# A change to a kernel

A Trainium2 kernel in Tile. Each change is traced through the code before it is run; then its result is given, and at the end why.

## The reference

~~~python
import math
import jax, jax.numpy as jnp
from jax import lax
import numpy as np
D_MODEL = 1024
BATCH = 1
SEQ = 512
DEPTH = 1
DEC_BATCH = 1
DEC_SEQ = 1024
PAST_LEN = 128
HEAD_DIM = 64
N_Q_HEADS = 8
N_KV_HEADS = 2
GROUP = N_Q_HEADS // N_KV_HEADS
ATTN_W = N_Q_HEADS * HEAD_DIM
KV_W = N_KV_HEADS * HEAD_DIM
POOL_WINDOWS = (2, 4, 8, 16)
POOL_CH = 128
POOL_W = POOL_CH * len(POOL_WINDOWS)
MIX_W = ATTN_W + POOL_W
IN_W = ATTN_W + 2 * KV_W + POOL_W
D_FF = 4 * D_MODEL
PLE_DIM = 256
GRID_W = 64
ROPE_THETA = 10000.0
ROPE_PAIRS = HEAD_DIM // 4
Q_BLOCK = 128
EPS = 1e-6
kernel_name = "hybrid_gqa_pool_encoder"
def _rmsnorm(x, g):
    xf = x.astype(jnp.float32)
    y = xf * lax.rsqrt(jnp.mean(xf * xf, axis=-1, keepdims=True) + EPS)
    return (y * g.astype(jnp.float32)).astype(x.dtype)
def _grid_angles(T):
    rows = T // GRID_W
    row = jnp.repeat(jnp.arange(rows, dtype=jnp.float32), GRID_W)
    col = jnp.tile(jnp.arange(GRID_W, dtype=jnp.float32), rows)
    inv_freq = ROPE_THETA ** (-jnp.arange(ROPE_PAIRS, dtype=jnp.float32) / ROPE_PAIRS)
    return row[:, None] * inv_freq[None, :], col[:, None] * inv_freq[None, :]
def _rope_half(x, ang):
    x1, x2 = x[..., :ROPE_PAIRS], x[..., ROPE_PAIRS:]
    c = jnp.cos(ang)[None, :, None, :]
    s = jnp.sin(ang)[None, :, None, :]
    return jnp.concatenate([x1 * c - x2 * s, x2 * c + x1 * s], axis=-1)
def _axial_rope(x, ang_row, ang_col):
    xf = x.astype(jnp.float32)
    half = HEAD_DIM // 2
    y = jnp.concatenate([_rope_half(xf[..., :half], ang_row),
                         _rope_half(xf[..., half:], ang_col)], axis=-1)
    return y.astype(x.dtype)
def _attention(q, k, v, q_g, k_g):
    B, T = q.shape[0], q.shape[1]
    ang_row, ang_col = _grid_angles(T)
    q = _axial_rope(_rmsnorm(q, q_g), ang_row, ang_col)
    k = _axial_rope(_rmsnorm(k, k_g), ang_row, ang_col)
    scale = 1.0 / math.sqrt(HEAD_DIM)
    nb = T // Q_BLOCK
    qb = q.reshape(B, nb, Q_BLOCK, N_KV_HEADS, GROUP, HEAD_DIM).transpose(1, 0, 2, 3, 4, 5)
    def block(qi):
        s = jnp.einsum('bqkgd,bskd->bkgqs', qi, k).astype(jnp.float32) * scale
        p = jax.nn.softmax(s, axis=-1).astype(v.dtype)
        return jnp.einsum('bkgqs,bskd->bqkgd', p, v)
    o = lax.map(block, qb)
    return o.transpose(1, 0, 2, 3, 4, 5).reshape(B, T, ATTN_W)
def _pool_mixer(u, w_pool, pool_scale):
    B, T, C = u.shape
    uf = u.astype(jnp.float32)
    cs = jnp.concatenate([jnp.zeros((B, 1, C), jnp.float32), jnp.cumsum(uf, axis=1)], axis=1)
    t = jnp.arange(T)
    outs = []
    for g, w in enumerate(POOL_WINDOWS):
        half = w // 2
        lo = jnp.clip(t - half, 0, T)
        hi = jnp.clip(t + half, 0, T)
        csg = cs[:, :, g * POOL_CH:(g + 1) * POOL_CH]
        win_sum = jnp.take(csg, hi, axis=1) - jnp.take(csg, lo, axis=1)
        mean = win_sum / (hi - lo).astype(jnp.float32)[None, :, None]
        outs.append(mean - uf[:, :, g * POOL_CH:(g + 1) * POOL_CH])
    d = jnp.stack(outs, axis=2).astype(u.dtype)
    y = jnp.einsum('btgc,gcd->btgd', d, w_pool).reshape(B, T, C)
    return y * pool_scale
def _layer(h, p_i, norm_mix_g, w_in, q_norm_g, k_norm_g, w_pool, pool_scale, w_out,
           norm_mlp_g, w_up, w_down, norm_ple_g, w_ple_gate, w_ple_proj):
    B, T, _ = h.shape
    a = _rmsnorm(h, norm_mix_g)
    z = a @ w_in
    q = z[..., :ATTN_W].reshape(B, T, N_Q_HEADS, HEAD_DIM)
    k = z[..., ATTN_W:ATTN_W + KV_W].reshape(B, T, N_KV_HEADS, HEAD_DIM)
    v = z[..., ATTN_W + KV_W:ATTN_W + 2 * KV_W].reshape(B, T, N_KV_HEADS, HEAD_DIM)
    u = z[..., ATTN_W + 2 * KV_W:]
    o_attn = _attention(q, k, v, q_norm_g, k_norm_g)
    o_pool = _pool_mixer(u, w_pool, pool_scale)
    h = h + jnp.concatenate([o_attn, o_pool], axis=-1) @ w_out
    m = _rmsnorm(h, norm_mlp_g)
    h = h + jnp.square(jax.nn.relu(m @ w_up)) @ w_down
    gate = jax.nn.sigmoid((_rmsnorm(h, norm_ple_g) @ w_ple_gate).astype(jnp.float32)).astype(h.dtype)
    h = h + gate * (p_i @ w_ple_proj)
    return h
def _trunk(x, p, norm_mix_g, w_in, q_norm_g, k_norm_g, w_pool, pool_scale, w_out,
           norm_mlp_g, w_up, w_down, norm_ple_g, w_ple_gate, w_ple_proj, final_norm_g):
    h = x
    for i in range(DEPTH):
        h = _layer(h, p[i], norm_mix_g[i], w_in[i], q_norm_g[i], k_norm_g[i], w_pool[i],
                   pool_scale[i], w_out[i], norm_mlp_g[i], w_up[i], w_down[i],
                   norm_ple_g[i], w_ple_gate[i], w_ple_proj[i])
    return _rmsnorm(h, final_norm_g)
def setup_inputs(seed: int = 0) -> dict:
    key = jax.random.key(seed)
    ks = jax.random.split(key, 20)
    f32 = jnp.float32
    def nrm(k, shape, scale):
        return jax.random.normal(k, shape, f32) * scale
    def gain(k, shape):
        return 1.0 + 0.05 * jax.random.normal(k, shape, f32)
    return {
        "x_prompt": nrm(ks[0], (BATCH, SEQ, D_MODEL), 1.0),
        "x_sample": nrm(ks[1], (DEC_BATCH, DEC_SEQ, D_MODEL), 1.0),
        "p_prompt": nrm(ks[2], (DEPTH, BATCH, SEQ, PLE_DIM), 1.0),
        "p_sample": nrm(ks[3], (DEPTH, DEC_BATCH, DEC_SEQ, PLE_DIM), 1.0),
        "norm_mix_g": gain(ks[4], (DEPTH, D_MODEL)),
        "w_in": nrm(ks[5], (DEPTH, D_MODEL, IN_W), D_MODEL ** -0.5),
        "q_norm_g": gain(ks[6], (DEPTH, HEAD_DIM)),
        "k_norm_g": gain(ks[7], (DEPTH, HEAD_DIM)),
        "w_pool": nrm(ks[8], (DEPTH, len(POOL_WINDOWS), POOL_CH, POOL_CH), POOL_CH ** -0.5),
        "pool_scale": gain(ks[9], (DEPTH, POOL_W)),
        "w_out": nrm(ks[10], (DEPTH, MIX_W, D_MODEL), MIX_W ** -0.5),
        "norm_mlp_g": gain(ks[11], (DEPTH, D_MODEL)),
        "w_up": nrm(ks[12], (DEPTH, D_MODEL, D_FF), D_MODEL ** -0.5),
        "w_down": nrm(ks[13], (DEPTH, D_FF, D_MODEL), D_FF ** -0.5),
        "norm_ple_g": gain(ks[14], (DEPTH, D_MODEL)),
        "w_ple_gate": nrm(ks[15], (DEPTH, D_MODEL, D_MODEL), D_MODEL ** -0.5),
        "w_ple_proj": nrm(ks[16], (DEPTH, PLE_DIM, D_MODEL), PLE_DIM ** -0.5),
        "final_norm_g": gain(ks[17], (D_MODEL,)),
    }
def reference(x_prompt, x_sample, p_prompt, p_sample, norm_mix_g, w_in, q_norm_g, k_norm_g,
              w_pool, pool_scale, w_out, norm_mlp_g, w_up, w_down, norm_ple_g, w_ple_gate,
              w_ple_proj, final_norm_g):
    y_prompt = _trunk(x_prompt, p_prompt, norm_mix_g, w_in, q_norm_g, k_norm_g, w_pool, pool_scale,
                      w_out, norm_mlp_g, w_up, w_down, norm_ple_g, w_ple_gate, w_ple_proj, final_norm_g)
    y_sample = _trunk(x_sample, p_sample, norm_mix_g, w_in, q_norm_g, k_norm_g, w_pool, pool_scale,
                      w_out, norm_mlp_g, w_up, w_down, norm_ple_g, w_ple_gate, w_ple_proj, final_norm_g)
    return (y_prompt, y_sample)
_drawn_inputs = setup_inputs
def setup_inputs(seed=0):
    import zlib
    import numpy as np
    out = dict(_drawn_inputs(seed))
    spreads = {}
    factors = {'q_norm_g': 8.0, 'k_norm_g': 8.0, 'norm_ple_g': 24.969}
    for name, (base, spread) in spreads.items():
        noise = np.random.default_rng([zlib.crc32(name.encode()), seed]).standard_normal(out[name].shape)
        drawn = base * np.exp(spread * noise) if base else spread * noise
        out[name] = __import__('jax').numpy.asarray(drawn.astype(out[name].dtype))
    for name, factor in factors.items():
        out[name] = (out[name] * factor).astype(out[name].dtype)
    return out
~~~

## The kernel

This version passes the check below. Parts that the changes do not touch are left out, as marked.

~~~python
import math
from collections import deque
from contextlib import ExitStack
import concourse.bass as bass
import concourse.tile as tile
from concourse import mybir
from concourse._compat import with_exitstack
F32 = mybir.dt.float32
F32R = mybir.dt.float32r
AF = mybir.ActivationFunctionType
ALU = mybir.AluOpType
AX = mybir.AxisListType
PSUM = bass.MemoryType.PSUM
DRAM = bass.MemoryType.DRAM
NOSYNC = mybir.DependencyInfo(mybir.DependencyClass.NoSync, mybir.DependencyReason.DATA)
P = 128
D = 1024
KD = D // P
EPS = 1e-6
NQ, NKV, HD = 8, 2, 64
NH = NQ + NKV
# ... lines 22 to 25 left out
NF = 32
CH = 512
# ... lines 28 to 30 left out
def encoder_layer(ctx, tc, xT, xn, xr, pT, w1, w2, w_pool, w_out, w_up, w_down, w_gate, w_proj,
# ... lines 32 to 34 left out
    ve, sc, gp, sy = nc.vector, nc.scalar, nc.gpsimd, nc.sync
# ... lines 36 to 42 left out
    def load(dst, src):
        ins = sy.dma_start(dst, src).ins
        if last_pe[0] is not None:
            tc.add_manual_dep(ins, last_pe[0].name, NOSYNC, reason="not before its turn")
    def as32(ap):
        return ap.bitcast(F32)
    def flat(ap):
        return as32(ap).rearrange("p a b -> p (a b)" if len(ap.shape) == 3 else "p a b c -> p (a b c)")
    const = ctx.enter_context(tc.tile_pool(name="const", bufs=1))
    small = ctx.enter_context(tc.tile_pool(name="small", bufs=4))
    slots = ctx.enter_context(tc.tile_pool(name="slots", bufs=NSLOT))
    dram = ctx.enter_context(tc.tile_pool(name="dram", bufs=1, space=DRAM))
# ... lines 55 to 57 left out
    def slot(shape, dt, name):
        n = math.prod(shape[1:])
        full = slots.tile([P, SLOT], dt, tag="s", name=name)
        v = full[:, 0:n]
        if len(shape) == 3:
            v = v.rearrange("p (a b) -> p a b", a=shape[1])
        elif len(shape) == 4:
            v = v.rearrange("p (a b c) -> p a b c", a=shape[1], b=shape[2])
        return v
    def tp_ps(name):
        return pst.tile([P, CH], F32, tag="tp", name=name)
    def psum_tags(side="left", **tags):
        pool = tc.alloc_tile_pool(name="ps_" + "_".join(tags), bufs=1, space=PSUM, side=side, reuse_waits="tile")
        def get(tag, name):
            return pool.tile([P, tags[tag][0] * CH], F32, tag=tag, name=name, bufs=tags[tag][1])
# ... lines 73 to 80 left out
    def three(a, b):
        return ((a[0], b[0]), (a[0], b[1]), (a[1], b[0]))
# ... lines 83 to 86 left out
    def load_x(t, parts=(slice(0, KD),)):
        raw = slot([P, KD, P], F32, f"xt{t}")
# ... lines 89 to 91 left out
    def split_x(t, raw, part=slice(0, KD)):
        if part.start == 0:
            xt[t] = [slot([P, KD, P], F32R, f"x{t}_{i}") for i in range(2)]
        hi, lo = (x[:, part] for x in xt[t])
# ... lines 96 to 103 left out
        sc.activation(nat, nat, AF.Square, scale=1.0 / math.sqrt(D), accum_out=ss)
# ... lines 105 to 108 left out
    def load_w(k):
        raw = slot([P, D], F32, f"w1r{k}")
# ... lines 111 to 158 left out
    gple_sb = const.tile([P, KD], F32, name="gple_sb")
    load(gple_sb, g_ple)
    gmlp_sb = const.tile([P, KD], F32, name="gmlp_sb")
# ... lines 162 to 166 left out
    gp.tensor_scalar(ones_sb, as32(ones_sb), 1.0, 1.0, op0=ALU.mult, op1=ALU.mult)
# ... lines 168 to 174 left out
    for nm, g in (("q", q_g), ("k", k_g)):
# ... lines 176 to 190 left out
    def mm_k(t, k):
# ... lines 192 to 194 left out
        hi = [(i, j, 0) for j in range(3) for i in range(2)] if k == 0 and t < 2 else [(i, j, 0) for i in range(2) for j in range(3)]
        lo = [(0, j, 1) for j in range(3)]
        for i, j, w_ in (hi[:3] + lo + hi[3:] if k else hi + lo):
# ... lines 198 to 231 left out
        ve.tensor_tensor(a, qz, qz, op=ALU.mult)
        hs = small.tile([P, NH], F32, tag="hs", name=f"hs{t}", bufs=2)
        ve.tensor_reduce(hs, a, axis=AX.X, op=ALU.add)
# ... lines 235 to 237 left out
        for _ in rotary_steps(t):
# ... lines 239 to 241 left out
        ve.tensor_tensor(qz, qz, hr.unsqueeze(2).to_broadcast([P, NH, HD]), op=ALU.mult)
# ... lines 243 to 271 left out
    def turn_qk(t):
        c, b = t // 4, t % 4
        _, qd, kd, _ = ev.pop(t)
# ... lines 275 to 283 left out
        for e, (h, _) in enumerate(swap):
# ... lines 285 to 288 left out
        ve.tensor_tensor(kl, kpv, as32(kh), op=ALU.subtract)
# ... lines 290 to 294 left out
    def pool_window(c, g):
# ... lines 296 to 300 left out
        lo, hi, h = 1, W_, 1
        e.tensor_tensor(cur[:, lo:hi], src[:, lo - 1:hi - 1], src[:, lo:hi], op=ALU.add)
        yield
        while 2 * h < w:
            lo, hi = lo + h, hi - h
# ... lines 306 to 308 left out
        for at, x, here in ((PAD, 0, c != 2), (PAD + CH - h, PAD, c != 1)):
# ... lines 310 to 330 left out
        py = tp_ps(f"py{c}{g}")
        for i, (w_, d_) in enumerate(three([w[:, g, :] for w in wp], [dhl[:, 0], dhl[:, 1]])):
# ... lines 333 to 341 left out
    fill = deque()
    WO = {}
    hT = {}
# ... lines 345 to 348 left out
        raw, WO[k] = WO[k], [slot([P, D], F32R, f"wo{k}_{i}") for i in range(2)]
        sc.copy(WO[k][0], raw)
        e.tensor_tensor(WO[k][1], raw, as32(WO[k][0]), op=ALU.subtract)
    class Unit:
        def __init__(self, s, t, g):
# ... lines 354 to 357 left out
            self.sums = small.tile([P, 4, 2], F32, tag="sums", name=f"sums{self.id}", bufs=3)
# ... lines 359 to 361 left out
        def score(self, j, tag="s"):
            hq, nch = self.g * 4 + j, self.nc
            S = ps(tag, f"S{self.id}{j}") if tag == "s" else tp_ps(f"S{self.id}{j}")
# ... lines 365 to 368 left out
            nm = small.tile([P, 1], F32, tag="nm", name=f"nm{self.id}{j}")
            ve.tensor_reduce(nm, S[:, :nch * CH], axis=AX.X, op=ALU.max, negate=True)
            self.S[j] = S, nm
        def soften(self, j):
            S, nm = self.S.pop(j)
# ... lines 374 to 394 left out
        def split(self, kt):
            tp, self.pt[kt] = self.pt[kt], slot([P, 2, CH], F32R, f"pt{self.id}{kt}")
            sc.copy(self.pt[kt][:, 0], tp)
            ve.tensor_tensor(self.pt[kt][:, 1], tp, as32(self.pt[kt][:, 0]), op=ALU.subtract)
        def weigh(self, kt):
            if kt == 0:
                self.o = acc_ps("acc", f"o{self.id}")
            last = kt == self.n - 1
            v, pt = vs[self.t0 // 4 + kt // 4][:, kt % 4, self.g, :], self.pt.pop(kt)
# ... lines 404 to 406 left out
        def finish(self):
            g, o = self.g, self.o
            ob = slot([P, D], F32, f"ob{self.id}")
            oc = ob[:, 512:768].rearrange("p (i t) -> p i t", i=2)
            sc.copy(ob[0:HD, 0:512], o[HD:P])
# ... lines 412 to 414 left out
            if self.s == 0:
                en = gp
                o2 = slot([P, CH], F32, f"oc{self.id}")
                sc.copy(o2[0:HD], o[0:HD])
                ov = o2.rearrange("p (i e t) -> p i e t", i=2, e=2)
            for e in range(2):
                en.tensor_tensor(oc[e * HD:(e + 1) * HD], ov[0:HD, :, e, :], obv[0:HD, :, e, :], op=ALU.add)
            self.oc = oc
        def join(self):
            g, oc, (p, b) = self.g, self.oc, divmod(self.t, 2)
            if p not in cat:
                cat[p] = [slot([P, 4, 2 * P], F32R, f"cat{p}_{i}") for i in range(2)]
            ch, cl = (x[:, 2 * g:2 * g + 2, b * P:(b + 1) * P] for x in cat[p])
            sc.copy(ch, oc)
            gp.tensor_tensor(cl, oc, as32(ch), op=ALU.subtract)
            if g == NKV - 1 and b == 1:
                ready.extend(heads_out(p))
    prompt, busy, ending = [True], [True], [False]
    cat, yb, ready = {}, {}, []
    chores = deque()
    def wait(n):
        for _ in range(n):
            yield
    def step(n=1):
        while n and chores:
            try:
                next(chores[0])
                n -= 1
            except StopIteration:
                chores.popleft()
    def rsqrt_rows(parts, w, name):
        n = w // P
        ss = tp_ps(f"ss{name}")
        for b in range(n):
            for i, part in enumerate(parts):
                pe.matmul(ss[:, b:b + 1], part[:, b * P:(b + 1) * P], as32(ones_sb[:, 0:1]),
                          start=i == 0, stop=i == len(parts) - 1)
        r = small.tile([P, 4], F32, tag="rs", name=f"rs{name}", bufs=2)
# ... lines 453 to 463 stand in the diff
        gp.tensor_scalar(rh[:, 0, :n], r[:, :n], 1.0, 1.0, op0=ALU.mult, op1=ALU.mult)
        gp.tensor_tensor(rh[:, 1, :n], r[:, :n], as32(rh[:, 0, :n]), op=ALU.subtract)
        dg = slot([P, 2, w], F32R, f"dg{name}")
        for i in range(2):
# ... lines 468 to 473 stand in the diff
    bcs = {}
    w_d = [dram.tile([P, CH], F32, name=f"w_d{c}") for c in range(3)]
    def lagged(pairs):
        late = None
        for first, second in pairs:
            first()
            if late:
                late()
            late = second
            yield
        late()
    def halves():
        return [slice(0, 1), slice(1, 2)] if busy[0] else [slice(0, 2)]
    def squares(c, nm, out, e):
        acc = slot([P, 2, CH], F32, f"sq{nm}{c}")
        hs = halves()
        for h in hs:
            sc.activation(acc[:, h], hT[c][0][:, h], AF.Square)
        yield
        def pairs():
            for a in range(1, 4):
                sq = slot([P, 2, CH], F32, f"sq{nm}{c}{a}")
                for h in hs:
                    yield (lambda a=a, h=h, sq=sq: sc.activation(sq[:, h], hT[c][a][:, h], AF.Square),
                           lambda h=h, sq=sq: e.tensor_tensor(acc[:, h], acc[:, h], sq[:, h], op=ALU.add))
# ... lines 499 to 555 stand in the diff
    def raise_h(c, e=ve):
        for a in range(4):
            e.tensor_tensor(hT[c][a], hT[c][a], ws[c].unsqueeze(1).to_broadcast([P, 2, CH]), op=ALU.mult)
            yield
    def invert(c):
        for b in range(4):
# ... lines 562 to 567 stand in the diff
            yield
    def stat_g(c, e):
# ... lines 570 to 582 stand in the diff
            load(flat(yb[c][g]), yT_d[c][g])
    h_d = {c: [dram.tile([P, 2, CH], F32, name=f"h_d{c}_{a}") for a in range(4)] for c in range(3)}
    away = set()
    def spill(c):
        for a in range(4):
            sy.dma_start(h_d[c][a], hT[c][a])
        away.add(c)
        yield
    def load_h(c, a, src=None):
        hT.setdefault(c, {})[a] = slot([P, 2, CH], F32, f"h{c}{a}")
        load(hT[c][a], xr[c, a] if src is None else src)
        if src is not None:
            away.discard(c)
    def pool_out(c):
        st = {}
        def piece(d, q):
            def go():
                h = hT[c][d // 2][:, d % 2]
                if q == 0:
                    st[d] = (ps if prompt[0] else acc_ps)("pp" if prompt[0] else "acc", f"pp{c}{d}")
                    if d % 2 == 0 and d < KD - 2:
                        load_h(c, d // 2 + 1)
                for g in (2 * q, 2 * q + 1):
                    ws = [w[:, d * P:(d + 1) * P] for w in WO[4 + g]]
                    for i, (w_, y_) in enumerate(three(ws, [yb[c][g][:, 0], yb[c][g][:, 1]])):
                        pe.matmul(st[d], w_, y_, start=g == 0 and i == 0, stop=g == 3 and i == 2)
                if q == 1:
                    ve.tensor_tensor(h, st[d], h, op=ALU.add)
                    if c == 2 and d % 2:
                        sy.dma_start(h_d[c][d // 2], hT[c][d // 2])
                        away.add(c)
            return go
        return [piece(d, q) for d in range(KD) for q in range(2)]
    def heads_out(p):
        c, sl = p // 2, slice(p % 2 * 2 * P, (p % 2 + 1) * 2 * P)
        def piece(d):
            def go():
                assert c not in away
                h = hT[c][d // 2][:, d % 2, sl]
                po = (ps("pp", f"po{p}{d}") if prompt[0] else ps("s", f"po{p}{d}") if ending[0] and (p == 4 or d % 2)
                      else acc_ps("acc", f"po{p}{d}"))[:, 0:2 * P]
                for k in range(4):
                    ws = [w[:, d * P:(d + 1) * P] for w in WO[k]]
                    for i, (w_, x_) in enumerate(three(ws, [x[:, k, :] for x in cat[p]])):
# ... lines 627 to 633 stand in the diff
        def __init__(self, c, g):
            self.c, self.g, self.id = c, g, f"{c}_{g}"
            self.w = {}
        def load_up(self):
            self.raw = [slot([P, D], F32, f"wur{self.id}{i}") for i in range(2)]
            for i in range(2):
                load(self.raw[i], w_up[2 * self.g + i])
        def load_down(self):
            self.dr = [slot([P, D], F32, f"wdr{self.id}{i}") for i in range(2)]
            for i in range(2):
                load(self.dr[i], w_down[(2 * self.g + i) * P:(2 * self.g + i + 1) * P, :])
        def feed(self):
            def split(i, x):
                t = self.w[i] = slot([P, 2, CH], F32R, f"w{self.id}_{i}")
                sc.copy(t[:, 0], x)
                gp.tensor_tensor(t[:, 1], x, as32(t[:, 0]), op=ALU.subtract)
            (a11, a12), (a21, a22) = ((r[:, 0:CH], r[:, CH:D]) for r in self.raw)
            s = [slot([P, 2, CH], F32, f"ws{self.id}{i}") for i in range(2)]
            s1, s2, s3, s4 = s[0][:, 0], s[0][:, 1], s[1][:, 0], s[1][:, 1]
            split(1, a11)
            ve.tensor_tensor(s1, a21, a22, op=ALU.add)
            yield
            ve.tensor_tensor(s2, s1, a11, op=ALU.subtract)
# ... lines 657 to 661 left out
            ve.tensor_tensor(s3, a11, a21, op=ALU.subtract)
            yield
            split(7, s3)
            ve.tensor_tensor(s4, a12, s2, op=ALU.subtract)
            yield
            split(3, s4)
            yield
            split(4, a22)
            yield
        def split_down(self):
            self.wd = [[slot([P, D], F32R, f"wd{self.id}{i}{j}") for j in range(2)] for i in range(2)]
            for i in range(2):
                for h in (slice(0, CH), slice(CH, D)):
                    hi, lo = (x[:, h] for x in self.wd[i])
                    sc.copy(hi, self.dr[i][:, h])
# ... lines 677 to 683 stand in the diff
                    pe.matmul(out, w_, m_, start=fresh and k == 0 and j == 0, stop=k == 3 and j == 2,
                              skip_group_check=not fresh)
        def down(self, a):
            pd = ps("d", f"pd{self.id}{a}")
            for e in range(2):
                d = 2 * a + e
                for f in range(2):
                    ws_ = [w[:, d * P:(d + 1) * P] for w in self.wd[f]]
                    for i, (w_, x_) in enumerate(three(ws_, [self.r[f][:, 0], self.r[f][:, 1]])):
                        pe.matmul(pd[:, e * CH:(e + 1) * CH], w_, x_, start=f == 0 and i == 0, stop=f == 1 and i == 2)
            h = hT[self.c][a]
            ve.tensor_tensor(h, pd.rearrange("p (a b) -> p a b", a=2), h, op=ALU.add)
        def run(self, between, after):
            A, B = slice(0, HF), slice(HF, CH)
            u = slot([P, 4, HF], F32, f"u{self.id}")
# ... lines 699 to 702 left out
            def bank(tag, nm):
                return (tp_ps(f"{nm}{self.id}") if tag == "tp" else ps(tag, f"{nm}{self.id}"))[:, 0:HF]
            x = bank("tp", "px")
            self.product(1, x)
            sc.copy(t, x)
# ... lines 708 to 711 left out
            ve.tensor_tensor(u2, y, t, op=ALU.add)
            after(6)
            self.product(2, x, False)
            sc.activation(c1[:, A], x, AF.Relu)
# ... lines 716 to 719 left out
            ve.tensor_tensor(u4, z, u2, op=ALU.add)
# ... lines 721 to 723 left out
            ve.tensor_tensor(c2[:, B], q, u4, op=ALU.add)
# ... lines 725 to 727 left out
            ve.tensor_tensor(c1[:, B], z, u2, op=ALU.add)
            sc.activation(c1[:, B], c1[:, B], AF.Relu)
            sc.activation(self.r[0][:, 0], c1, AF.Square)
            sc.activation(c1, c1, AF.Square)
            after(3)
            self.product(4, q, False)
            ve.tensor_tensor(c2[:, A], q, u2, op=ALU.add)
            sc.activation(c2, c2, AF.Relu)
            sc.activation(self.r[1][:, 0], c2, AF.Square)
            sc.activation(c2, c2, AF.Square)
# ... lines 738 to 741 left out
    NG = NF // 2
    pairs = [Pair(c, g) for c in range(3) for g in range(NG)]
# ... lines 744 to 749 left out
    feeding = stream()
    unit = Unit(0, 0, 0)
    first = {(10, 6): [lambda: load_q(0)],
# ... lines 753 to 773 left out
    gp.tensor_tensor(wp[1], wpr, as32(wp[0]), op=ALU.subtract)
    nxt = load_x(3), load_xn(3)
    rotary(0)
    for t in range(2, NT):
        if t % 4 == 0:
            start_chunk(t // 4)
        for k in range(KD):
# ... lines 781 to 797 left out
            if k == 2 and t in (4, 9):
                windows.extend(pool_window(t // 9, g) for g in range(4))
            clock[0] += 1
            if k == 4 and products and products[0][0] <= clock[0] - 6:
                pool_product(*products.pop(0)[1:])
            if k > 1 or t > 5:
                pool_step()
            for go in first.get((t, k), ()):
                go()
        evac(t, 0 if t < 4 else 1)
    if products:
        pool_product(*products.pop(0)[1:])
    ps_free()
    acc_ps, acc_free = psum_tags("right", acc=(1, 2))
    ps, ps_free = psum_tags(s=(1, 2), pp=(1, 2))
# ... lines 813 to 818 left out
    for i in range(5):
        extras[6 + i] = lambda: next(last_rotary, None)
    extras[8] = also(lambda: turn_qk(NT - 2), extras[8])
    pools = [pool_out(c) for c in range(3)]
    for c in range(2):
        pools[c][11] = also(pools[c][11], lambda c=c: load_pool(c + 1), lambda c=c: load_h(c + 1, 0))
    def wo_in(k):
        if k:
            split_wo(k - 1, (ve, gp)[k % 2])
# ... lines 828 to 831 left out
    fill.extend(pools[0] + pools[1] + pools[2] + [lambda: wo_in(4)])
    windows.extend(pool_window(2, g) for g in range(4))
    turning, lag, done = [], [], []
    cur, last = unit, (unit, 1)
    fill.popleft()()
    for at in range(2, 4 * len(units) + 6):
        idx, j = divmod(at, 4)
        if j == 0:
            cur = Unit(*units[idx]) if idx < len(units) else None
            if cur and cur.g == 0 and cur.t + 1 < NT:
                load_q(cur.t + 1)
        ending[0] = at > 4 * len(units)
        if at == first_sample:
            prompt[0] = False
            ps_free()
            ps, ps_free = psum_tags(s=(2, 2))
# ... lines 848 to 856 stand in the diff
        joining = done
        if last:
            last[0].soften(last[1])
        fresh = turning.pop(0) if turning else []
        if cur:
            cur.score(j)
        if last:
            last[0].norm(last[1])
            if last[1] == 3:
                n = last[0].n
                turning += [[(last[0], kt) for kt in range(i * n // 4, (i + 1) * n // 4)] for i in range(4)]
        filled = bool(fill) and at >= 3
# ... lines 869 to 878 left out
        n = 0 if at < 3 else 2 - at % 2 if at < first_sample else 1
        took = n and bool(fill)
        for _ in range(n):
            if fill and (len(fill) > 10 or at < 84 or at >= 4 * len(units)):
                fill.popleft()()
        fill.extend(ready)
        ready.clear()
        lag = fresh
        last = (cur, j) if cur else None
        if at in extras:
            extras[at]()
        if at > 3:
            clock[0] += 1
            if products and products[0][0] < clock[0]:
                pool_product(*products.pop(0)[1:])
# ... lines 894 to 900 stand in the diff
        un_.join()
    fill.extend(ready)
    busy[0] = False
    def steps_of(*acts):
# ... lines 905 to 933 stand in the diff
    def split_p(k):
        raw, WP[k] = WP[k], [slot([P, D], F32R, f"wpj{k}_{i}") for i in range(2)]
        sc.copy(WP[k][0], raw)
        gp.tensor_tensor(WP[k][1], raw, as32(WP[k][0]), op=ALU.subtract)
# ... lines 938 to 983 stand in the diff
            if before:
                before.down(i)
            if i == 1 and n + 1 < len(pairs):
                pairs[n + 1].load_down()
# ... lines 988 to 1017 stand in the diff
    ps, ps_free = psum_tags(g=(1, 6))
    def gate(c, o, w, d, sq):
        cols, tok = slice(d * P, (d + 1) * P), slice(o, o + w)
        a, e = divmod(d, 2)
        pj = ps("g", f"pj{c}{o}{d}")[:, :w]
        for k in range(2):
            ws = [x[:, cols] for x in WP[k]]
            for i, (w_, x_) in enumerate(three(ws, [x[:, k, tok] for x in gin[c, "p"]])):
                pe.matmul(pj, w_, x_, start=k == 0 and i == 0, stop=k == 1 and i == 2)
# ... lines 1027 to 1044 stand in the diff
        sc.activation(s, s, AF.Sigmoid)
        ve.tensor_tensor(s, pj, s, op=ALU.mult)
        ve.tensor_tensor(h, h, s, op=ALU.add)
        sc.activation(s, h, AF.Square)
        if o:
            sc.activation(h, h, AF.Copy, scale=gfin_sb[:, d:d + 1])
        if d == 0 or o and d == KD - 1:
            sq.append(s)
        else:
            gp.tensor_tensor(sq[0], sq[0], s, op=ALU.add)
    def finish(c, o, w, sq):
        tok = slice(o, o + w)
        if not o:
            yield from wait((3, 2, 3)[c])
        bc = yield from rsqrt_rows(sq, w, f"f{c}{o}")
        if o:
            for a, part in ((0, slice(0, 1)), (0, slice(1, 2)), (1, slice(0, 2)), (2, slice(0, 2)), (3, slice(0, 2))):
                h = hT[c][a][:, part, tok]
                ve.tensor_tensor(h, h, bc.unsqueeze(1).to_broadcast([P, part.stop - part.start, w]), op=ALU.mult)
                sy.dma_start(y_out[c, a][:, part, tok], h)
            return
        r = slot([P, w], F32, f"fr{c}{o}")
        sc.copy(r, bc)
        for a in range(4):
            for e in range(2):
                h = hT[c][a][:, e, tok]
# ... lines 1071 to 1092 stand in the diff
    ps_free()
_OUTS = [((3, 4, P, 2, CH), "float32")]
def _unlayout(y):
    y = y.transpose(0, 4, 1, 3, 2).reshape(1, NT * P, D)
    return y[:, :512], y[:, 512:]
def _layout(inputs):
    import numpy as np
    f = {k: np.asarray(v) for k, v in inputs.items()}
    x = np.concatenate([f["x_prompt"][0], f["x_sample"][0]], 0)
    p = np.concatenate([f["p_prompt"][0, 0], f["p_sample"][0, 0]], 0)
# ... lines 1103 to 1106 left out
    cols = np.concatenate([h_ * HD + perm for h_ in range(NH)] + [np.arange(NH * HD, 1280)])
    w = w[:, cols].reshape(KD, P, 1280)
# ... lines 1109 to 1117 left out
    for g, win in enumerate(WINDOWS):
        half = win // 2
        for i in range(half):
            edge[g, i] = np.float32(win) / np.float32(i + half)
            edge[g, PAD + i] = np.float32(win) / np.float32(win - i)
    edge = np.broadcast_to(edge, (P, 4, 2 * PAD))
    return {
# ... lines 1125 to 1129 left out
        "w_up": f["w_up"][0].reshape(KD, P, NF, P).transpose(2, 1, 0, 3).reshape(NF, P, D),
        "w_down": f["w_down"][0], "w_gate": f["w_ple_gate"][0], "w_proj": f["w_ple_proj"][0],
        "g_mix": f["norm_mix_g"][0].reshape(KD, P).T, "g_ple": f["norm_ple_g"][0].reshape(KD, P).T,
        "g_mlp": f["norm_mlp_g"][0].reshape(KD, P).T, "g_fin": f["final_norm_g"].reshape(KD, P).T,
        "q_g": rows(f["q_norm_g"][0][perm]), "k_g": rows(f["k_norm_g"][0][perm]),
        "p_scale": f["pool_scale"][0].reshape(4, P).T,
        "cs": cs, "edge": edge, "ident": np.eye(P, dtype=np.float32),
    }
def kernel(**inputs):
# ... lines 1139 to 1141 left out
    from concourse import mybir as _mybir
    from concourse.bass_utils import run_bass_kernel_spmd as _run
    nc = _bacc.Bacc("TRN2", target_bir_lowering=False, num_devices=1)
    arrays, args = {}, []
    for name, a in _layout(inputs).items():
        a = _np.ascontiguousarray(a)
        arrays[f"in_{name}_dram"] = a
        args.append(nc.dram_tensor(f"in_{name}_dram", a.shape, _mybir.dt.from_np(a.dtype), kind="ExternalInput").ap())
    for i, (shape, dtype) in enumerate(_OUTS):
        dt = _mybir.dt.from_np(_np.dtype(dtype))
        args.append(nc.dram_tensor(f"out_{i}_dram", shape, dt, kind="ExternalOutput").ap())
# ... lines 1153 to 1156 left out
~~~

## The check

Each version is built for the chip and then run in the instruction-level simulator with its race detector on. The run must end, and the outputs must be finite and agree with the reference within bounds. A version can fail by a data race, a semaphore race, a deadlock, NaN or inf, wrong values, a read of memory that it has not written, or a refusal by the build. The simulator fills memory that was never written with NaN and refuses most reads of bytes that still belong to an earlier tile. Tile gives a tile its slot at its first write; tiles of one tag take their slots in the order in which the code first writes them, while other ready work may be reordered; a deadlock over slots is found when the kernel is built.

## Change 1, to the kernel above

~~~diff
--- before.py
+++ after.py
@@ -453,11 +453,11 @@
         ve.tensor_scalar(r[:, :n], ss[:, :n], 1.0 / D, EPS, op0=ALU.mult, op1=ALU.add)
         gp.tensor_tensor(r[:, :n], r[:, :n], mhalf[:, :n], op=ALU.pow)
         spread = [P, n, P]
-        bc = tp_ps(f"bc{name}")
         if len(parts) > 1:
             dg = slot([P, w], F32, f"dg{name}")
             ve.tensor_tensor(dg.rearrange("p (a b) -> p a b", a=n), id_sb.unsqueeze(1).to_broadcast(spread),
                              r[:, :n].unsqueeze(2).to_broadcast(spread), op=ALU.mult)
+            bc = tp_ps(f"bc{name}")
             pe.matmul(bc[:, :w], as32(ones_sb), dg, start=True, stop=True)
             return bc[:, :w]
         rh = small.tile([P, 2, 4], F32R, tag="rh", name=f"rh{name}", bufs=2)
@@ -468,6 +468,7 @@
             ve.tensor_tensor(dg[:, i].rearrange("p (a b) -> p a b", a=n), id_sb.unsqueeze(1).to_broadcast(spread),
                              as32(rh[:, i, :n]).unsqueeze(2).to_broadcast(spread), op=ALU.mult)
         yield from wait(6 if name == "f20" else 3)
+        bc = tp_ps(f"bc{name}")
         for i in range(2):
             pe.matmul(bc[:, :w], ones_sb, dg[:, i], start=i == 0, stop=i == 1)
         return bc[:, :w]
@@ -499,57 +500,58 @@
         yield from lagged(pairs())
         e.tensor_tensor(acc[:, 0], acc[:, 0], acc[:, 1], op=ALU.add)
         out.append(acc)
-    def load_m(c):
-        mraw[c] = [slot([P, 2, CH], F32, f"m{c}_{a}") for a in range(4)]
-        for a in range(4):
-            load(mraw[c][a], h_d[c][a])
-    def operands(c):
-        m = mraw.pop(c)
+    def make_m(c, et, el):
         A, B = slice(0, HF), slice(HF, CH)
-        MO[c], T, steps = {}, {}, {i: [] for i in range(8)}
-        def quarter(half, tok):
-            return [m[2 * half + b][:, :, tok] for b in range(2)]
-        def scale(a, h):
-            sc.activation(m[a][:, h], m[a][:, h], AF.Copy, scale=gmlp_sb[:, 2 * a + h:2 * a + h + 1])
-        def minus(nm, x, y, b):
-            if nm not in T:
-                t = slot([P, 4, HF], F32, f"t{nm}{c}")
-                T[nm] = [t[:, 0:2], t[:, 2:4]]
-            ve.tensor_tensor(T[nm][b], x()[b], y()[b], op=ALU.subtract)
-        def high(i, x, b):
-            if i not in MO[c]:
-                MO[c][i] = [slot([P, 4, HF], F32R, f"mo{c}_{i}{j}") for j in range(2)]
-            sc.copy(MO[c][i][0][:, 2 * b:2 * b + 2], x()[b])
-        def low_(i, x, b):
-            hi, lo = (t[:, 2 * b:2 * b + 2] for t in MO[c][i])
-            (gp, ve)[b].tensor_tensor(lo, x()[b], as32(hi), op=ALU.subtract)
-        steps[0] = [lambda a=a, h=h: scale(a, h) for a in (0, 1, 2, 3) for h in range(2)]
-        b11, b12, b21, b22 = (lambda: quarter(0, A)), (lambda: quarter(0, B)), (lambda: quarter(1, A)), (lambda: quarter(1, B))
-        t = [lambda i=i: T[i] for i in range(5)]
-        sums = {6: ((1, b12, b11), (2, b22, t[1])), 7: ((3, b22, b12),), 4: ((4, b21, t[2]),)}
-        for i, x in ((1, b11), (6, t[2]), (2, b21), (5, t[1]), (7, t[3]), (3, b22), (4, t[4])):
-            for nm, p, q in sums.get(i, ()):
-                steps[i] += [lambda nm=nm, p=p, q=q, b=b: minus(nm, p, q, b) for b in range(2)]
-            for b in range(2):
-                steps[i] += [lambda i=i, x=x, b=b: high(i, x, b)]
-            for b in range(2):
-                steps[i] += [lambda i=i, x=x, b=b: low_(i, x, b)]
-        return steps
-    def mean_square(c, e=ve):
-        out = []
-        yield from squares(c, "m", out, e)
-        acc = out[0]
-        yield from wait(1)
+        acc = slot([P, 2, CH], F32, f"sqm{c}")
+        def squares_of(b, m):
+            for i in range(2):
+                sq = slot([P, 2, CH], F32, f"sqm{c}{b}{i}")
+                for h in range(2):
+                    out = sq[:, h] if b + i + h else acc[:, 0]
+                    yield ((lambda i=i, h=h, out=out: sc.activation(out, m[i][:, h], AF.Square)),
+                           (lambda out=out, first=b + i + h == 0: None if first else
+                            et.tensor_tensor(acc[:, 0], acc[:, 0], out, op=ALU.add)))
+        for b in range(2):
+            m = [slot([P, 2, CH], F32, f"m{c}_{2 * i + b}") for i in range(2)]
+            for i in range(2):
+                load(m[i], h_d[c][2 * i + b])
+            yield
+            yield from lagged(squares_of(b, m))
+            for i in range(2):
+                for h in range(2):
+                    k = 2 * (2 * i + b) + h
+                    sc.activation(m[i][:, h], m[i][:, h], AF.Copy, scale=gmlp_sb[:, k:k + 1])
+                yield
+            tt = [slot([P, 2, 2, HF], F32, f"t{c}_{b}{i}") for i in range(2)]
+            t1, t2, t3, t4 = (tt[i // 2][:, i % 2] for i in range(4))
+            b11, b12, b21, b22 = m[0][:, :, A], m[0][:, :, B], m[1][:, :, A], m[1][:, :, B]
+            for o, x, y in ((t1, b12, b11), (t2, b22, t1), (t3, b22, b12), (t4, b21, t2)):
+                et.tensor_tensor(o, x, y, op=ALU.subtract)
+                yield
+            def pairs():
+                for i, x in ((1, b11), (6, t2), (2, b21), (5, t1), (7, t3), (3, b22), (4, t4)):
+                    out = slot([P, 2, 2, HF], F32R, f"mm{c}_{i}{b}")
+                    def low_part(i=i, x=x, out=out):
+                        el.tensor_tensor(out[:, 1], x, as32(out[:, 0]), op=ALU.subtract)
+                        for j in range(2):
+                            sy.dma_start(mo_d[c][i][j][:, 2 * b:2 * b + 2], as32(out[:, j]))
+                        if c == 0 and b:
+                            load_mo(0, i)
+                    yield (lambda x=x, out=out: sc.copy(out[:, 0], x)), low_part
+            yield from lagged(pairs())
         sh = slot([P, 2, CH], F32R, f"sh{c}")
         sc.copy(sh[:, 0], acc[:, 0])
-        gp.tensor_tensor(sh[:, 1], acc[:, 0], as32(sh[:, 0]), op=ALU.subtract)
-        yield from wait(3)
+        el.tensor_tensor(sh[:, 1], acc[:, 0], as32(sh[:, 0]), op=ALU.subtract)
+        yield from wait(2)
         bc = tp_ps(f"w{c}")
         for i in range(2):
             pe.matmul(bc, ones_sb, sh[:, i], start=i == 0, stop=i == 1)
-        ve.tensor_scalar(acc[:, 0], bc, 1.0 / D, EPS, op0=ALU.mult, op1=ALU.add)
-        sy.dma_start(w_d[c], acc[:, 0])
-        yield
+        ve.tensor_scalar(acc[:, 1], bc, 1.0 / D, EPS, op0=ALU.mult, op1=ALU.add)
+        sy.dma_start(w_d[c], acc[:, 1])
+    def load_mo(c, i):
+        MO[c, i] = [slot([P, 4, HF], F32R, f"mo{c}_{i}{j}") for j in range(2)]
+        for j in range(2):
+            load(as32(MO[c, i][j]), mo_d[c][i][j])
     def load_ms(c):
         ws[c] = slot([P, CH], F32, f"w{c}")
         load(ws[c], w_d[c])
@@ -562,6 +564,7 @@
             w = ws[c][:, b * P:(b + 1) * P]
             ve.reciprocal(w, w)
             yield
+        sy.dma_start(w_d[c], ws[c])
     def lower_h(c, e):
         for a in range(4):
             e.tensor_tensor(hT[c][a], hT[c][a], ws[c].unsqueeze(1).to_broadcast([P, 2, CH]), op=ALU.mult)
@@ -570,13 +573,16 @@
         out = []
         yield from squares(c, "g", out, e)
         yield from wait((3, 2, 3)[c])
-        acc = out[0]
-        bc = yield from rsqrt_rows([acc[:, 0]], CH, f"g{c}")
-        sc.copy(acc[:, 1], bc)
-        bcs[c] = acc[:, 1]
-        yield
-    mraw, MO, ws = {}, {}, {}
+        bc = yield from rsqrt_rows([out.pop()[:, 0]], CH, f"g{c}")
+        if c != 1:
+            bcs["t"] = slot([P, 2, CH], F32, f"bcs{c}")
+        sc.copy(bcs["t"][:, c % 2], bc)
+        bcs[c] = bcs["t"][:, c % 2]
+        yield
+    MO, ws = {}, {}
     HF = CH // 2
+    ORDER = (1, 6, 2, 5, 7, 3, 4)
+    mo_d = [{i: [dram.tile([P, 4, HF], F32, name=f"mo_d{c}_{i}{j}") for j in range(2)] for i in ORDER} for c in range(3)]
     def load_pool(c):
         yb[c] = [slot([P, 2, CH], F32R, f"yb{c}{g}") for g in range(4)]
         for g in range(4):
@@ -627,7 +633,9 @@
                         pe.matmul(po, w_, x_, start=k == 0 and i == 0, stop=k == 3 and i == 2)
                 ve.tensor_tensor(h, po, h, op=ALU.add)
                 if d == KD - 1 and p % 2:
-                    chores.extend((mean_square(c, gp), spill(c)))
+                    chores.append(spill(c))
+                    if c == 0:
+                        chores.append(make_m(0, gp, gp))
             return go
         return [piece(d) for d in range(KD)]
     class Pair:
@@ -677,7 +685,7 @@
                     (gp, ve)[i].tensor_tensor(lo, self.dr[i][:, h], as32(hi), op=ALU.subtract)
                     yield
         def product(self, i, out, fresh=True):
-            w, m = self.w.pop(i), MO[self.c][i]
+            w, m = self.w.pop(i), MO[self.c, i]
             for k in range(4):
                 ws_ = [w[:, j, k * P:(k + 1) * P] for j in range(2)]
                 for j, (w_, m_) in enumerate(three(ws_, [x[:, k, :] for x in m])):
@@ -848,9 +856,7 @@
         if at == 82:
             for a in range(4):
                 load_h(2, a, h_d[2][a])
-        if at == 96:
-            load_m(0)
-        if at == 97:
+        if at == 94:
             pairs[0].load_up()
         for un_ in done:
             un_.finish()
@@ -894,7 +900,7 @@
             pool_step()
             if at < first_sample:
                 pool_step()
-            if took or at < 84 and at % 2:
+            if took or at > 54 or at % 2:
                 step()
     for un_ in done:
         un_.finish()
@@ -905,29 +911,28 @@
         for act in acts:
             act()
             yield
-    made = operands(0)
-    made = [act for i in (0, 1, 6, 2, 5, 7, 3, 4) for act in made[i]]
-    chores.append(steps_of(*[lambda i=i: [act() for act in made[i:i + 2]] for i in range(0, len(made), 2)]))
     while fill:
         fill.popleft()()
         step(2)
-    for _ in range(4):
-        next(feeding)
-        step(2)
-    while chores:
-        step()
+        if len(fill) % 2 == 0 and len(fill) < 8:
+            next(feeding)
     ps_free()
     acc_free()
     ps, ps_free = psum_tags(d=(2, 2), u=(1, 2))
     WG, WP, gin = {}, {}, {}
-    def load_g(k):
-        WG[k] = slot([P, D], F32, f"wgr{k}")
-        load(WG[k], w_gate[k * P:(k + 1) * P, :])
-    def split_g(k):
-        raw, WG[k] = WG[k], [slot([P, D], F32R, f"wg{k}_{i}") for i in range(2)]
-        g = gple_sb[:, k:k + 1]
-        sc.activation(WG[k][0], raw, AF.Copy, scale=g)
-        ve.scalar_tensor_tensor(WG[k][1], raw, g, as32(WG[k][0]), op0=ALU.mult, op1=ALU.subtract)
+    def load_g(q, j):
+        WG["r", q, j] = slot([P, 4, 2 * P], F32, f"wgr{q}{j}")
+        load(WG["r", q, j], w_gate[j * CH:(j + 1) * CH, q * 2 * P:(q + 1) * 2 * P].rearrange("(k p) d -> p k d", p=P))
+    def split_g(d, e):
+        if d not in WG:
+            WG[d] = [slot([P, KD, P], F32R, f"wg{d}_{i}") for i in range(2)]
+        for j in range(2):
+            raw = WG["r", d // 2, j][:, :, d % 2 * P:(d % 2 + 1) * P]
+            hi, lo = (x[:, 4 * j:4 * j + 4] for x in WG[d])
+            sc.copy(hi, raw)
+            yield
+            e.tensor_tensor(lo, raw, as32(hi), op=ALU.subtract)
+            yield
     def load_p(k):
         WP[k] = slot([P, D], F32, f"wpr{k}")
         load(WP[k], w_proj[k * P:(k + 1) * P, :])
@@ -938,46 +943,66 @@
     def load_pp(c):
         gin[c, "r"] = slot([P, 2, CH], F32, f"pr{c}")
         load(gin[c, "r"], pT[c])
-    def gate_in(c, e, n=4):
-        if (c, "r") in gin:
-            raw = gin.pop((c, "r"))
-            gin[c, "h"] = []
-            pp = gin[c, "p"] = [slot([P, 2, CH], F32R, f"pp{c}_{i}") for i in range(2)]
-            sc.copy(pp[0], raw)
-            e.tensor_tensor(pp[1], raw, as32(pp[0]), op=ALU.subtract)
-            yield
-        hl = gin[c, "h"]
-        for a in range(len(hl), len(hl) + n):
-            hl.append([slot([P, 2, CH], F32R, f"hg{c}{a}_{i}") for i in range(2)])
-            sc.copy(hl[a][0], hT[c][a])
-            e.tensor_tensor(hl[a][1], hT[c][a], as32(hl[a][0]), op=ALU.subtract)
-            yield
+    def split_pp(c, e):
+        raw = gin.pop((c, "r"))
+        pp = gin[c, "p"] = [slot([P, 2, CH], F32R, f"pp{c}_{i}") for i in range(2)]
+        sc.copy(pp[0], raw)
+        e.tensor_tensor(pp[1], raw, as32(pp[0]), op=ALU.subtract)
+    def gate_in(c, a):
+        hl = [slot([P, 2, CH], F32R, f"hg{c}{a}_{i}") for i in range(2)]
+        for h in range(2):
+            g = gple_sb[:, 2 * a + h:2 * a + h + 1]
+            sc.activation(hl[0][:, h], hT[c][a][:, h], AF.Copy, scale=g)
+            ve.scalar_tensor_tensor(hl[1][:, h], hT[c][a][:, h], g, as32(hl[0][:, h]), op0=ALU.mult, op1=ALU.subtract)
+        gin[c, a] = hl
     def store_h(c):
         for a in range(4):
             sy.dma_start(hl_d[c][a], hT[c][a])
         yield
     hl_d = [[dram.tile([P, 2, CH], F32, name=f"hl_d{c}_{a}") for a in range(4)] for c in range(2)]
-    last_pair = pairs[-1]
+    def put_in(c):
+        for a in range(4):
+            gate_in(c, a)
+            for i in range(2):
+                sy.dma_start(hg_d[a][i], flat(gin[c, a][i]))
+            del gin[c, a]
+            yield
+    hg_d = [[dram.tile([P, D], F32, name=f"hg_d{a}{i}") for i in range(2)] for a in range(4)]
+    def load_in(c, a):
+        gin[c, a] = [slot([P, 2, CH], F32R, f"hg{c}{a}_{i}") for i in range(2)]
+        for i in range(2):
+            load(flat(gin[c, a][i]), hg_d[a][i])
+    def first_weights():
+        for j in range(2):
+            load_g(0, j)
+        load_p(0), load_p(1), load_pp(0)
+        yield
+        for d in range(2):
+            yield from split_g(d, (gp, ve)[d])
+        split_p(0)
+        yield
+        split_p(1)
+        yield
+        split_pp(0, ve)
     before = None
     for n, pair in enumerate(pairs):
         c, g = pair.c, pair.g
-        made = {}
+        raising = None
         if g == 0:
             for a in range(4):
                 load_h(c, a, h_d[c][a])
             load_ms(c)
-            chores.append(raise_h(c))
-        if g == 1 and c:
-            load_ms(c - 1)
-        if g == NG - 1 and c < 2:
-            made = operands(c + 1)
-        if g == NG - 2 and c < 2:
-            load_m(c + 1)
-        if pair is last_pair:
-            load_p(0), load_p(1), load_g(0)
-            for a in range(4):
-                load_h(0, a, hl_d[0][a])
-        elif n == 0:
+            raising = raise_h(c)
+        if g == 1:
+            chores.append(invert(c))
+            if c:
+                load_ms(c - 1)
+                chores.extend((lower_h(c - 1, ve), stat_g(c - 1, ve), store_h(c - 1)))
+            if c == 1:
+                chores.append(put_in(0))
+            if c < 2:
+                chores.append(make_m(c + 1, ve, gp))
+        if n == 0:
             pair.load_down()
         splits = pair.split_down()
         def between(i):
@@ -988,30 +1013,27 @@
         def after(i):
             next(feeding, None)
             next(splits, None)
-            if i == 1:
-                for act in made.get(0, ()):
-                    act()
-            for act in made.get(i, ()):
-                act()
+            if raising and i != 6:
+                next(raising, None)
+            if g == NG - 1 and c < 2:
+                load_mo(c + 1, i)
+            if n == len(pairs) - 1:
+                if i == 1:
+                    chores.append(first_weights())
+                if i in (5, 7, 3, 4):
+                    load_in(0, (5, 7, 3, 4).index(i))
             step()
         pair.run(between, after)
         for _ in splits:
             pass
-        if g == 0:
-            while chores:
-                step()
-        if g == 1 and c:
-            chores.extend((invert(c - 1), lower_h(c - 1, ve), stat_g(c - 1, ve), store_h(c - 1)))
+        for _ in raising or ():
+            pass
         before = pair
-    chores.append(steps_of(lambda: split_p(0), lambda: split_p(1), lambda: split_g(0)))
-    for k in range(1, KD):
-        load_g(k)
-    load_pp(0)
-    late = gate_in(0, gp)
-    chores.append(steps_of(*[lambda: next(late) for _ in range(5)], *[lambda k=k: split_g(k) for k in range(1, KD)]))
+    for a in range(4):
+        load_h(0, a, hl_d[0][a])
     for a in range(4):
         before.down(a)
-        step(4)
+        step(2)
     while chores:
         step()
     ps_free()
@@ -1027,18 +1049,24 @@
         step()
         pg = ps("g", f"pg{c}{o}{d}")[:, :w]
         hooks = () if c == 1 and d == KD - 1 or c == 2 and o == 0 else (2, 5) if c == 1 else (3,)
+        if c == 0 and d % 2 == 0 and d < KD - 2:
+            for j in range(2):
+                load_g(d // 2 + 1, j)
+        splits = split_g(d + 2, (gp, ve)[d % 2]) if c == 0 and d < KD - 2 else iter(())
         for k in range(KD):
-            ws = [x[:, cols] for x in WG[k]]
-            for i, (w_, x_) in enumerate(three(ws, [x[:, k % 2, tok] for x in gin[c, "h"][k // 2]])):
+            ws = [x[:, k, :] for x in WG[d]]
+            for i, (w_, x_) in enumerate(three(ws, [x[:, k % 2, tok] for x in gin[c, k // 2]])):
                 pe.matmul(pg, w_, x_, start=k == 0 and i == 0, stop=k == KD - 1 and i == 2)
             if k in hooks:
                 step()
+            if k % 2 == 0:
+                next(splits, None)
+            elif c < 2 and d == KD - 1:
+                del gin[c, k // 2]
+                gate_in(c + 1, k // 2)
         if d == 0:
             while c not in bcs:
                 step()
-        if d == KD - 1 and c < 2 and o == 0:
-            for _ in coming.pop():
-                pass
         s = slot([P, w], F32, f"s{c}{o}{d}")
         h = hT[c][a][:, e, tok]
         ve.tensor_tensor(s, pg, bcs[c][:, tok], op=ALU.mult)
@@ -1071,22 +1099,21 @@
                 ve.scalar_tensor_tensor(h, h, gfin_sb[:, 2 * a + e:2 * a + e + 1], r, op0=ALU.mult, op1=ALU.mult)
             sy.dma_start(y_out[c, a][:, :, tok], hT[c][a][:, :, tok])
             yield
-    coming = []
     groups = ((0, 0, CH), (1, 0, CH), (2, 0, CH // 2), (2, CH // 2, CH // 2))
     for c, o, w in groups:
         sq = []
         for d in range(KD):
+            if c == 0 and d == 0:
+                load_ms(2)
+                chores.extend((lower_h(2, ve), stat_g(2, ve)))
             if d == 4 and c < 2:
                 load_pp(c + 1)
-                coming.append(gate_in(c + 1, ve))
+            if c == 0 and d == 4:
+                for a in range(4):
+                    load_h(1, a, hl_d[1][a])
+            if c < 2 and d == KD - 1:
+                split_pp(c + 1, ve)
             gate(c, o, w, d, sq)
-            if c == 1 and d in (5, 6):
-                next(coming[-1])
-        if c == 0:
-            load_ms(2)
-            for a in range(4):
-                load_h(1, a, hl_d[1][a])
-            chores.extend((invert(2), lower_h(2, ve), stat_g(2, ve)))
         chores.append(finish(c, o, w, sq))
     while chores:
         step()
~~~

### Trace

1. The hunks, in order.
 - `rsqrt_rows`: `bc` (PSUM tag `tp`) is requested later.
 - `load_m`, `operands`, `mean_square` become `make_m`, `load_mo`; new DRAM `mo_d`; `MO` is keyed `(c, i)`.
 - `invert` stores `ws[c]` to `w_d[c]`.
 - `stat_g` puts two broadcasts in one slot, `bcs["t"]`.
 - `heads_out` queues `spill(c)`, plus `make_m(0)` for chunk 0.
 - The attention loop drops `load_m(0)`, moves `load_up` to 94 and steps chores more often.
 - The tail feeds inside the fill loop; the chore drain goes.
 - The gate weights become column blocks, `gple` moves onto h, and `put_in`/`load_in` use `hg_d`.
 - The pair loop reschedules chores; the gate loop splits weights and inputs as it goes.

2. `bc` moved. A tile takes its slot at its first write, and both matmuls that write `bc` are where they were. The move changes no first-write order.

3. `make_m` values. For b=0, `m` holds h_d[0] and h_d[2]; for b=1, h_d[1] and h_d[3]. The old `quarter(half)[b]` took `m[2*half+b]`, so b11 = `m[0][:, :, A]` and b21 = `m[1][:, :, A]` agree. t1..t4 are b12-b11, b22-t1, b22-b12, b21-t2, the same four. The scale index `2 * (2 * i + b) + h` equals the old `2*a+h`. Squares are traced before the in-place scale, so they read raw h.

4. Does the sum of squares lose a part? The first square goes straight to `acc[:, 0]`; the other seven [P,512] squares are added there. That is 8×128 = 1024 features. `acc[:, 1]` is written by `ve.tensor_scalar` before its DMA reads it. The unused `sq[:, 0]` of the first tile is never read.

5. Closures. `low_part` uses `b` freely, but `yield from lagged(pairs())` ends, with its last `late()`, before `b` changes. Each `out` is [P,2,2,HF], 1024 elements; `out[:, j]` is [P,2,HF] and fits `mo_d[c][i][j][:, 2*b:2*b+2]`. GpSimd touches SBUF only; the one PSUM reader is `ve`.

6. `mo_d` before its reads. For c=0 `load_mo(0, i)` follows the b=1 store in the same function, and b=0 was stored earlier. DRAM tiles carry tracked dependencies, so the load waits for the stores' completion, which same-queue issue alone would not give per the Trainium skill's page on DMA bandwidth and descriptors. For c+1, `make_m` is queued at g=1: about 1+4+2+4+7 = 18 steps per b, 38 in all. With invert, lower_h, stat_g, store_h and put_in ahead of it the sum is near 70. Pairs g=1 to 14 give at least 14×7 = 98 steps. It is finished before g=15.

7. Is `make_m(0)` finished before `product(1, x)` looks up `MO[0, 1]`? The old drain is gone. Fill serves 43 pieces over at=3..31, then one each; about 48 pool pieces and 16 head pieces put the last piece of p=1 near at 52. From there nearly every trip steps, up to at=101: near 50 steps against 39. The tail adds two per piece. The margin holds, though left-out lines hold part of the fill list.

8. `spill(1)` and `spill(2)` stand behind it in the FIFO. `make_m(1)` and `make_m(2)` queue later still, so `h_d` is written first. `load_h(2, ...)` at 82 reads what `pool_out` stored. The assertion `c not in away` still holds, since spill is appended only at the last piece.

9. `w_d`. The chunk's mean square is stored by `make_m`, loaded at g=0, read by `raise_h`, which is run out before g=1, and only then inverted in place and stored. `load_ms(c - 1)` one chunk later reads the inverse, and `lower_h` multiplies by it. For c=2 `load_ms(2)` follows `while chores: step()`. No second inversion remains.

10. The raise against the down-projection: `before.down(i)` in pair (c,0) writes hT[c-1]; hT[c] receives its first down in pair (c,1), after `for _ in raising or ()`. Correct.

11. Gate weights. `load_g(q, j)` brings rows j*512.. and columns q*256.. as [P,4,256]; `split_g(d)` takes its 128-column half into `WG[d][:, 4j:4j+4]`. `x[:, k, :]` is then row block k, column block d. `split_g(d+2)` yields four times and k=0,2,4,6 advances it four times, each time doing one operation, so it completes. At d=0,2,4 blocks q=1,2,3 are loaded before use. `gple` leaves the weights and enters `gate_in` once, through both hi and lo, so the product is unchanged.

12. Gate inputs. At d=7, k=1 deletes `gin[c, 0]` after its k=0,1 matmuls and makes `gin[c+1, 0]`; k=7 ends with index 3. hT[1] was reloaded at c=0, d=4. hT[2] must already be lowered: two steps per d finish `lower_h(2)` by d=1. `flat(...)` makes [P,1024] for `hg_d` [P,D]. `bcs[0]` and `bcs[1]` are disjoint halves of one tile.

13. Slots at the gate, c=0, d=5, when `WG[7]` is written: WG 16, raw 2, WP 4, hT 12, gin 8+2, pr 1, broadcasts 1, the `acc` of `stat_g(2)` 1, sq 1 = 48. The old code at c=0, d=7 held WG 16, WP 4, hT 12, hg 8, pp 2+2, pr 1, broadcasts 2, sq 1 = 48 as well. No growth here.

14. Slots in the attention loop. From about at 83 to 90, `load_mo(0, i)` claims 14 slots while hT[1] (4) waits for `spill(1)`, hT[2] holds 4, WO 8 and cat 2. These alone are 32, without keys, values and probabilities. First writes go in code order, so a shortage here could close a cycle with later probability tiles. `NSLOT` and the attention allocations are left out, so no total can be formed; this stays a risk and not a finding.

15. Weighing. No printed line gives a wrong value, unordered access or unwritten read. The riskiest new access is the `mo_d` round trip, closed by tracked DRAM stores preceding `load_mo`. The slot pressure of step 14 is the main remaining doubt, and would show as a deadlock at build. The forecast is a pass.

Verdict before the run: it passes the check (chance of passing: 66 in 100).

### Result

The version passed the check. It also gave the right result on a Trainium2 chip.

## Why change 1 passed

A near version produced NaN or inf:

~~~text
NonfiniteError: mo_d0_10_262 has 65536 nan elements, 50%
~~~

From that version to this one (the hunks that bear on the fault; 2 others are left out):

~~~diff
--- before.py
+++ after.py
@@ -526,25 +536,21 @@
                         for j in range(2):
                             sy.dma_start(mo_d[c][i][j][:, 2 * b:2 * b + 2], as32(out[:, j]))
+                        if c == 0 and b:
+                            load_mo(0, i)
                     yield (lambda x=x, out=out: sc.copy(out[:, 0], x)), low_part
             yield from lagged(pairs())
+        sh = slot([P, 2, CH], F32R, f"sh{c}")
+        sc.copy(sh[:, 0], acc[:, 0])
+        el.tensor_tensor(sh[:, 1], acc[:, 0], as32(sh[:, 0]), op=ALU.subtract)
+        yield from wait(2)
+        bc = tp_ps(f"w{c}")
+        for i in range(2):
+            pe.matmul(bc, ones_sb, sh[:, i], start=i == 0, stop=i == 1)
+        ve.tensor_scalar(acc[:, 1], bc, 1.0 / D, EPS, op0=ALU.mult, op1=ALU.add)
+        sy.dma_start(w_d[c], acc[:, 1])
     def load_mo(c, i):
         MO[c, i] = [slot([P, 4, HF], F32R, f"mo{c}_{i}{j}") for j in range(2)]
         for j in range(2):
             load(as32(MO[c, i][j]), mo_d[c][i][j])
-    def mean_square(c, e=ve):
-        out = []
-        yield from squares(c, "m", out, e)
-        acc = out[0]
-        yield from wait(1)
-        sh = slot([P, 2, CH], F32R, f"sh{c}")
-        sc.copy(sh[:, 0], acc[:, 0])
-        gp.tensor_tensor(sh[:, 1], acc[:, 0], as32(sh[:, 0]), op=ALU.subtract)
-        yield from wait(3)
-        bc = tp_ps(f"w{c}")
-        for i in range(2):
-            pe.matmul(bc, ones_sb, sh[:, i], start=i == 0, stop=i == 1)
-        ve.tensor_scalar(acc[:, 0], bc, 1.0 / D, EPS, op0=ALU.mult, op1=ALU.add)
-        sy.dma_start(w_d[c], acc[:, 0])
-        yield
     def load_ms(c):
         ws[c] = slot([P, CH], F32, f"w{c}")
@@ -628,5 +634,5 @@
                 ve.tensor_tensor(h, po, h, op=ALU.add)
                 if d == KD - 1 and p % 2:
-                    chores.extend((mean_square(c, gp), spill(c)))
+                    chores.append(spill(c))
                     if c == 0:
                         chores.append(make_m(0, gp, gp))
@@ -853,6 +859,4 @@
         if at == 94:
             pairs[0].load_up()
-        if at >= 95 and at < 102:
-            load_mo(0, ORDER[at - 95])
         for un_ in done:
             un_.finish()
@@ -897,5 +901,5 @@
             if at < first_sample:
                 pool_step()
-            if took or at < 84 and at % 2:
+            if took or at > 54 or at % 2:
                 step()
     for un_ in done:
~~~

The easiest place to break is the new DRAM round trip. Each `mo_d` tile is [P, 4, HF] = 128·4·256 = 131072 elements and is filled in two halves: `sy.dma_start(mo_d[c][i][j][:, 2 * b:2 * b + 2], as32(out[:, j]))` for b=0 and b=1. `make_m(0)` is a chore that moves only when `step()` runs.

The near version read the tiles by loop position, `if at >= 95 and at < 102:` with `load_mo(0, ORDER[at - 95])`. It also queued `mean_square` ahead of `make_m(0)` and stepped on the rarer `took or at < 84 and at % 2`. Its message names `mo_d0_10`, which is c=0, i=1, j=0, belonging to the first operand that is loaded. 65536 NaN elements are exactly one half, likely b=1.

The deciding rule is program order: dependencies are recorded as instructions are issued in code, so a load issued before a store cannot wait for it. Tile's tracking supports this, and the 50% fits.

This version issues `load_mo(0, i)` under `if c == 0 and b:`, directly after the b=1 stores in `low_part`, so pacing cannot put the load first. The loads for c+1 stay tied to `g == NG - 1`. They rest on about 98 `after` steps against roughly 70 queued.

The trace in hindsight. The forecast was right. Step 6 decided it: it names the `mo_d` stores before `load_mo(0, i)`, which is the place where the near version failed. Recounted: `make_m` yields 18 per b and 38 in all; pairs 1 to 14 give 98 `after` steps; the squares make 8·128 = 1024 features. Step 7's margin rests partly on left-out lines for `fill` and `first_sample`. Step 13 only compares two counts, so it needs no `NSLOT`; the unseen `NSLOT` matters to step 14. Step 14 left slot pressure open; the successful build settles that there is no slot deadlock and that `MO[0, 1]` exists in time, and the run settles that `w_d[0]` does.

To carry over. When a generator paced by `step()` fills a DRAM tile in parts, check that every load is issued in code after the last part's store, be it inside the producer itself, with a counted margin of steps or after `while chores: step()`, not at a fixed loop index without such a count.
